# A change to a kernel

A Trainium2 kernel in Tile. Each change is traced through the code before it is run; then its result is given, and at the end why.

## The inputs

From the reference program:

~~~python
D_MODEL = 2048
BATCH = 1
SEQ = 256
DEPTH = 2
CHUNK = 64
EPS = 1e-6
N_EVEN = (DEPTH + 1) // 2
N_ODD = DEPTH // 2
GMLP_BLOCK = 128
A_HEADS = 8
A_HEAD_DIM = D_MODEL // 2 // A_HEADS
D_A = A_HEADS * A_HEAD_DIM
POOL_WINDOWS = (2, 4, 8, 16)
B_GROUPS = len(POOL_WINDOWS)
B_GROUP_DIM = D_MODEL // 2 // B_GROUPS
D_B = B_GROUPS * B_GROUP_DIM
C_HEADS = 16
Q_LORA = 512
KV_LORA = 512
NOPE_DIM = 128
ROPE_DIM = 64
V_DIM = 128
ROPE_THETA = 10000.0
Q_BLOCK = 128
D_FF = -(-8 * D_MODEL // (3 * 256)) * 256
kernel_name = "hybrid_gmlp_pool_mla_stream_trunk"
_drawn_inputs = setup_inputs
def setup_inputs(seed: int = 0) -> dict:
    key = jax.random.key(seed)
    ks = jax.random.split(key, 24)
    f32 = jnp.float32
    def w(k, shape, fan_in):
        return jax.random.normal(k, shape, f32) * (fan_in ** -0.5)
    def gain(k, shape):
        return 1.0 + 0.05 * jax.random.normal(k, shape, f32)
    return {
        'x': jax.random.normal(ks[0], (BATCH, SEQ, D_MODEL), f32),
        'g_mix': gain(ks[1], (DEPTH, D_MODEL)),
        'g_ffn': gain(ks[2], (DEPTH, D_MODEL)),
        'g_final': gain(ks[3], (D_MODEL,)),
        'w_in_ab': w(ks[4], (N_EVEN, D_MODEL, 2 * D_A + D_B), D_MODEL),
        'g_v': gain(ks[5], (N_EVEN, D_A)),
        'w_s': w(ks[6], (N_EVEN, A_HEADS, GMLP_BLOCK, GMLP_BLOCK), GMLP_BLOCK),
        'b_s': 1.0 + 0.1 * jax.random.normal(ks[7], (N_EVEN, A_HEADS, GMLP_BLOCK), f32),
        'w_pool': w(ks[8], (N_EVEN, B_GROUPS, B_GROUP_DIM, B_GROUP_DIM), B_GROUP_DIM),
        'pool_scale': 1.0 + 0.1 * jax.random.normal(ks[9], (N_EVEN, D_B), f32),
        'w_out_ab': w(ks[10], (N_EVEN, D_A + D_B, D_MODEL), D_A + D_B),
        'w_in_c': w(ks[11], (N_ODD, D_MODEL, Q_LORA + KV_LORA + ROPE_DIM), D_MODEL),
        'g_cq': gain(ks[12], (N_ODD, Q_LORA)),
        'g_ckv': gain(ks[13], (N_ODD, KV_LORA)),
        'w_uq': w(ks[14], (N_ODD, Q_LORA, C_HEADS * (NOPE_DIM + ROPE_DIM)), Q_LORA),
        'w_ukv': w(ks[15], (N_ODD, KV_LORA, C_HEADS * (NOPE_DIM + V_DIM)), KV_LORA),
        'w_out_c': w(ks[16], (N_ODD, C_HEADS * V_DIM, D_MODEL), C_HEADS * V_DIM),
        'w_gate': w(ks[17], (DEPTH, D_MODEL, D_FF), D_MODEL),
        'w_up': w(ks[18], (DEPTH, D_MODEL, D_FF), D_MODEL),
        'w_down': w(ks[19], (DEPTH, D_FF, D_MODEL), D_FF),
    }
def setup_inputs(seed=0):
    import zlib
    import numpy as np
    out = dict(_drawn_inputs(seed))
    spreads = {}
    factors = {'g_v': 3.106, 'g_cq': 8.0, 'g_ckv': 6.845}
    for name, (base, spread) in spreads.items():
        noise = np.random.default_rng([zlib.crc32(name.encode()), seed]).standard_normal(out[name].shape)
        drawn = base * np.exp(spread * noise) if base else spread * noise
        out[name] = __import__('jax').numpy.asarray(drawn.astype(out[name].dtype))
    for name, factor in factors.items():
        out[name] = (out[name] * factor).astype(out[name].dtype)
    return out
~~~

## The kernel

This version passes the check below.

~~~python
from contextlib import ExitStack
import concourse.bass as bass
import concourse.tile as tile
from concourse import mybir
from concourse._compat import with_exitstack
from concourse.masks import make_identity
F32 = mybir.dt.float32
F32R = mybir.dt.float32r
AF = mybir.ActivationFunctionType
ALU = mybir.AluOpType
AX = mybir.AxisListType
P = 128
D = 2048
T = 256
KD = D // P
DFF = 5632
NF = DFF // P
PARTS = (4, 4, 3)
SEVEN = (2, 4, 6, 7)
EIGHT = tuple(j for j in range(KD // 2) if j not in SEVEN)
AHEAD = 2
EPS = 1e-6
NH = 16
SM = (128 + 64) ** -0.5
WIN = (2, 4, 8, 16)
SPLIT = 1024
@with_exitstack
def trunk(ctx: ExitStack, tc: tile.TileContext, a: dict, out: bass.AP):
    nc = tc.nc
    pool = lambda name, bufs, **kw: ctx.enter_context(tc.tile_pool(name=name, bufs=bufs, **kw))
    const = pool("const", 1)
    big = pool("big", 1)
    raws = pool("raws", 3)
    whs = pool("whs", 6)
    wls = pool("wls", 6)
    evs = pool("evs", 7)
    stat = pool("stat", 2)
    ps_mm = pool("ps_mm", 4, space=bass.MemoryType.PSUM)
    ps_sm = pool("ps_sm", 4, space=bass.MemoryType.PSUM)
    def stage(**bufs):
        st = ExitStack()
        return st, *(st.enter_context(tc.tile_pool(name=n, bufs=b)) for n, b in bufs.items())
    def ev(shape, dtype=F32):
        return evs.tile([P, *shape], dtype, name="ev")
    x = big.tile([P, 2, D], F32, name="x")
    xs = big.tile([P, KD, 2 * T], F32R, name="xs")
    pending = []
    gains = const.tile([P, a["gains"].shape[1]], F32, name="gains")
    nc.scalar.dma_start(out=gains, in_=a["gains"])
    cnt = const.tile([P, 16], F32, name="cnt")
    g_at = {}
    at = 0
    for name, n in GAINS:
        g_at[name] = at
        at += n
    def gain(name, i):
        return gains[:, g_at[name] + i:g_at[name] + i + 1]
    ones = const.tile([P, P], F32, name="ones")
    nc.vector.memset(ones, 1.0)
    ident = const.tile([P, P], F32, name="ident")
    make_identity(nc, ident)
    mhalf = const.tile([P, 2], F32, name="mhalf")
    nc.vector.memset(mhalf, -0.5)
    half = const.tile([P, 2], F32, name="half")
    nc.vector.memset(half, 0.5)
    warm = const.tile([P, 1], F32, name="warm")
    nc.scalar.activation(out=warm, in_=ones[:, 0:1], func=AF.Gelu_apprx_tanh)
    ps = ps_sm.tile([P, 512], F32, name="sm")
    for _ in range(10):
        nc.tensor.matmul(ps[:, :P], lhsT=ones, rhs=ones, start=True, stop=True)
    def split_weights(src, n):
        raw = raws.tile([P, 2 * SPLIT], F32, name="raw")
        nc.sync.dma_start(out=raw[:, :n], in_=src)
        return split_raw(raw, n)
    def split_raw(raw, n, step=SPLIT):
        parts = []
        for o in range(0, n, step):
            m = min(step, n - o)
            wh = whs.tile([P, SPLIT], F32R, name="wh")
            wl = wls.tile([P, SPLIT], F32R, name="wl")
            nc.scalar.activation(out=wh[:, :m], in_=raw[:, o:o + m], func=AF.Copy)
            nc.vector.tensor_tensor(out=wl[:, :m], in0=raw[:, o:o + m], in1=wh[:, :m].bitcast(F32), op=ALU.subtract)
            parts.append((wh, wl, m))
        return parts
    def column(w, nk, moving):
        ps = ps_mm.tile([P, 2 * T], F32, name="mm")
        k = 0
        for o in range(0, nk * P, 2 * SPLIT):
            n = min(2 * SPLIT, nk * P - o)
            for wh, wl, m in split_weights(w[:, o:o + n], n):
                for j in range(m // P):
                    product(ps, wh[:, j * P:(j + 1) * P], wl[:, j * P:(j + 1) * P], moving[:, k, :], k == 0, k == nk - 1)
                    k += 1
                    if k % 4 == 0:
                        next_pending()
        return ps
    def next_pending(n=1):
        for _ in range(min(n, len(pending))):
            pending.pop(0)()
    def product(ps, wh, wl, mv, first, last):
        if last and not first:
            nc.tensor.matmul(ps[:, :T], lhsT=wl, rhs=mv[:, :T], start=False, stop=False)
            nc.tensor.matmul(ps, lhsT=wh, rhs=mv, start=False, stop=True)
        else:
            nc.tensor.matmul(ps, lhsT=wh, rhs=mv, start=first, stop=False)
            nc.tensor.matmul(ps[:, :T], lhsT=wl, rhs=mv[:, :T], start=False, stop=last)
    def short_product(ps, wh, wl, mv, first, last):
        nc.tensor.matmul(ps[:, :T], lhsT=wh, rhs=mv[:, :T], start=first, stop=False)
        nc.tensor.matmul(ps[:, :T], lhsT=wh, rhs=mv[:, T:], start=False, stop=False)
        nc.tensor.matmul(ps[:, :T], lhsT=wl, rhs=mv[:, :T], start=False, stop=last)
    def columns(w, nk, nm, moving):
        per = (2 * SPLIT) // (nk * P)
        for m0 in range(0, nm, per):
            n = min(per, nm - m0)
            parts = split_weights(w[:, m0 * nk * P:(m0 + n) * nk * P], n * nk * P)
            for i in range(n):
                ps = ps_mm.tile([P, 2 * T], F32, name="mm")
                for k in range(nk):
                    o = (i * nk + k) * P
                    wh, wl, _ = parts[o // SPLIT]
                    s = slice(o % SPLIT, o % SPLIT + P)
                    short_product(ps, wh[:, s], wl[:, s], moving[:, k, :], k == 0, k == nk - 1)
                yield m0 + i, ps[:, :T]
    def gather_halves(ps):
        c = ev([T])
        nc.scalar.activation(out=c, in_=ps[:, T:], func=AF.Copy)
        s = ev([T])
        nc.vector.tensor_tensor(out=s, in0=ps[:, :T], in1=c, op=ALU.add)
        return s
    def split_into(dst, src, scale=None):
        if scale is None:
            nc.scalar.activation(out=dst[:, :T], in_=src, func=AF.Copy)
            nc.vector.tensor_tensor(out=dst[:, T:], in0=src, in1=dst[:, :T].bitcast(F32), op=ALU.subtract)
        else:
            nc.scalar.activation(out=dst[:, :T], in_=src, func=AF.Copy, scale=scale)
            nc.vector.scalar_tensor_tensor(out=dst[:, T:], in0=src, scalar=scale, in1=dst[:, :T].bitcast(F32),
                                           op0=ALU.mult, op1=ALU.subtract)
    def add_square(acc, src, first):
        if first:
            nc.scalar.activation(out=acc, in_=src, func=AF.Square)
        else:
            sq = ev([T])
            nc.scalar.activation(out=sq, in_=src, func=AF.Square)
            nc.vector.tensor_tensor(out=acc, in0=acc, in1=sq, op=ALU.add)
    def rstd_of(accs, n):
        ps = ps_sm.tile([P, 512], F32, name="sm")
        for t in range(2):
            for i, acc in enumerate(accs):
                nc.tensor.matmul(ps[:, t:t + 1], lhsT=acc[:, t * P:(t + 1) * P], rhs=ones[:, 0:1], start=i == 0, stop=i == len(accs) - 1)
        v = stat.tile([P, 2], F32, name="rstd_v")
        nc.vector.tensor_scalar(out=v, in0=ps[:, :2], scalar1=1.0 / n, scalar2=EPS, op0=ALU.mult, op1=ALU.add)
        tok = stat.tile([P, 2], F32, name="rtok")
        nc.gpsimd.tensor_tensor(out=tok, in0=v, in1=mhalf, op=ALU.pow)
        return tok
    def spread(tok):
        ps = ps_sm.tile([P, 512], F32, name="sm")
        for t in range(2):
            nc.tensor.matmul(ps[:, t * P:(t + 1) * P], lhsT=tok[:, t:t + 1].broadcast_to([P, P]), rhs=ident, start=True, stop=True)
        return ps[:, :T]
    def kept(ps, scale=1.0):
        r = qpool.tile([P, T], F32, name="rstd")
        nc.scalar.activation(out=r, in_=ps, func=AF.Copy, scale=scale)
        return r
    def token_product(ps, hi, lo, wh, wl, first, last):
        nc.tensor.matmul(ps, lhsT=hi, rhs=wh, start=first, stop=False)
        nc.tensor.matmul(ps, lhsT=hi, rhs=wl, start=False, stop=False)
        nc.tensor.matmul(ps, lhsT=lo, rhs=wh, start=False, stop=last)
    def block(parts, i):
        wh, wl, _ = parts[i // 2]
        s = slice(i % 2 * 512, i % 2 * 512 + 512)
        return wh[:, s], wl[:, s]
    def token_halves(nk, moving, evict, chunks):
        held = []
        for t in range(2):
            ps = ps_mm.tile([P, 512], F32, name="mm")
            for k in range(nk):
                if t == 0 and k % 4 == 0:
                    held.append(next(chunks))
                hi = moving[:, k, t * P:(t + 1) * P]
                lo = moving[:, k, T + t * P:T + (t + 1) * P]
                token_product(ps, hi, lo, *block(held[k // 4], k % 4), k == 0, k == nk - 1)
            evict(t, ps)
    def token_major(w, k0, nk, blocks, moving, evict, chunks=None):
        for c in blocks:
            pss = [ps_mm.tile([P, 512], F32, name="mm") for _ in range(2)]
            for i in range(0, nk, 4):
                if chunks is None:
                    parts = split_weights(w[c, :, (k0 + i) * 512:(k0 + i + 4) * 512], 2048)
                else:
                    parts = next(chunks)
                for k in range(i, i + 4):
                    wh, wl = block(parts, k - i)
                    for t in range(2):
                        hi = moving[:, k, t * P:(t + 1) * P]
                        lo = moving[:, k, T + t * P:T + (t + 1) * P]
                        token_product(pss[t], hi, lo, wh, wl, k == 0, k == nk - 1)
                next_pending(2)
            evict(c, pss)
    def turned(src, put):
        pt = ps_sm.tile([P, 512], F32, name="sm")
        for j in range(2):
            for t in range(2):
                o = j * T + t * P
                nc.tensor.transpose(pt[:, o:o + P], src(t, j), ident)
        put(pt)
    def into_trunk(w, k0, nk, moving, g, sums, chunks=None, scaled=None):
        def turn(m, src):
            def put(pt):
                for j in range(2):
                    split_into(xs[:, m + j, :], pt[:, j * T:(j + 1) * T], gain(g, m + j))
            def put_pair(pt):
                xg = ev([2, T])
                for j in range(2):
                    nc.scalar.activation(out=xg[:, j, :], in_=pt[:, j * T:(j + 1) * T], func=AF.Copy, scale=gain(g, m + j))
                seven = m // 2 in SEVEN
                if seven:
                    a11, a21, a12, a22 = xg[:, 0, :P], xg[:, 0, P:], xg[:, 1, :P], xg[:, 1, P:]
                    f = ev([3, P])
                    s1, s2, s4 = (f[:, i, :] for i in range(3))
                    nc.vector.tensor_tensor(out=s1, in0=a21, in1=a22, op=ALU.add)
                    nc.vector.tensor_tensor(out=s2, in0=s1, in1=a11, op=ALU.subtract)
                    nc.vector.tensor_tensor(out=a21, in0=a11, in1=a21, op=ALU.subtract)
                    nc.vector.tensor_tensor(out=s4, in0=a12, in1=s2, op=ALU.subtract)
                nc.scalar.activation(out=xs[:, m:m + 2, :T], in_=xg, func=AF.Copy)
                nc.vector.tensor_tensor(out=xs[:, m:m + 2, T:], in0=xg, in1=xs[:, m:m + 2, :T].bitcast(F32), op=ALU.subtract)
                if not seven:
                    return
                q = scaled["forms"][:, SEVEN.index(m // 2), :, :, :]
                nc.scalar.activation(out=q[:, 0, :, :], in_=f, func=AF.Copy)
                nc.vector.tensor_tensor(out=q[:, 1, :, :], in0=f, in1=q[:, 0, :, :].bitcast(F32), op=ALU.subtract)
            turned(src, put_pair if scaled else put)
        def turn_scaled(c):
            xn = []
            def two(m):
                for t in range(2 if m == 0 else 0):
                    e = ev([512])
                    nc.scalar.activation(out=e, in_=x[:, t, c * 512:(c + 1) * 512], func=AF.Copy, scale=scaled["by"][:, t:t + 1])
                    xn.append(e)
                turn(4 * c + m, lambda t, j: xn[t][:, (m + j) * P:(m + j + 1) * P])
            pending.extend([lambda: two(0), lambda: two(2)])
        def evict(c, pss):
            s = slice(c * 512, (c + 1) * 512)
            for t in range(2):
                nc.vector.tensor_tensor(out=x[:, t, s], in0=pss[t], in1=x[:, t, s], op=ALU.add)
            if g is None:
                return
            for t in range(2):
                sq = ev([512])
                nc.scalar.activation(out=sq, in_=x[:, t, s], func=AF.Square, accum_out=sums[:, t, c:c + 1])
            if g == "final":
                for t in range(2):
                    nc.vector.tensor_tensor(out=x[:, t, s], in0=x[:, t, s], in1=gfin[:, s], op=ALU.mult)
            elif scaled is None:
                for m in (4 * c, 4 * c + 2):
                    pending.append(lambda m=m: turn(m, lambda t, j: x[:, t, (m + j) * P:(m + j + 1) * P]))
            elif c == 2:
                scaled["by"], scaled["back"] = trunk_rstd(sums[:, :, :3], 1536, back=True)
                for b in range(3):
                    turn_scaled(b)
            elif c == 3:
                turn_scaled(3)
        if g != "final":
            token_major(w, k0, nk, range(4), moving, evict, chunks)
            return
        def finish(t, ps):
            s = slice(1536, 2048)
            y = x[:, t, s]
            nc.vector.tensor_tensor(out=y, in0=ps, in1=y, op=ALU.add)
            sq = ev([512])
            nc.scalar.activation(out=sq, in_=y, func=AF.Square, accum_out=sums[:, t, 3:4])
            v = stat.tile([P, 1], F32, name="rstd_s")
            nc.vector.tensor_reduce(out=v, in_=sums[:, t, :], axis=AX.X, op=ALU.add)
            nc.vector.tensor_scalar(out=v, in0=v, scalar1=1.0 / D, scalar2=EPS, op0=ALU.mult, op1=ALU.add)
            r = stat.tile([P, 1], F32, name="rtok")
            nc.gpsimd.tensor_tensor(out=r, in0=v, in1=mhalf[:, 0:1], op=ALU.pow)
            for c in (0, 2, 1, 3):
                z = x[:, t, c * 512:(c + 1) * 512]
                if c < 2:
                    nc.scalar.activation(out=z, in_=z, func=AF.Copy, scale=r)
                elif c == 2:
                    nc.vector.tensor_scalar(out=z, in0=z, scalar1=r, scalar2=None, op0=ALU.mult)
                else:
                    nc.vector.scalar_tensor_tensor(out=z, in0=z, scalar=r, in1=gfin[:, s], op0=ALU.mult, op1=ALU.mult)
                nc.sync.dma_start(out=out[:, t, c * 512:(c + 1) * 512], in_=z)
        token_major(w, k0, nk, range(3), moving, evict, chunks)
        token_halves(nk, moving, finish, chunks)
    def trunk_rstd(sums, n=D, back=False):
        v = stat.tile([P, 2], F32, name="rstd_s")
        nc.vector.tensor_reduce(out=v, in_=sums, axis=AX.X, op=ALU.add)
        nc.vector.tensor_scalar(out=v, in0=v, scalar1=1.0 / n, scalar2=EPS, op0=ALU.mult, op1=ALU.add)
        tok = stat.tile([P, 2], F32, name="rtok")
        nc.gpsimd.tensor_tensor(out=tok, in0=v, in1=mhalf, op=ALU.pow)
        if not back:
            return tok
        inv = stat.tile([P, 2], F32, name="rback")
        nc.gpsimd.tensor_tensor(out=inv, in0=v, in1=half, op=ALU.pow)
        return tok, inv
    def hidden():
        return big.tile([P, KD, 2 * T], F32R, name="hid")
    def forms():
        return big.tile([P, len(SEVEN), 2, 3, P], F32R, name="ckv")
    gfin = None
    def token_sums():
        return stat.tile([P, 2, 4], F32, name="tsum")
    vg = big.tile([P, 2, 1024], F32, name="ckv")
    vss = stat.tile([P, 2, 2], F32, name="vss")
    sums = big.tile([P, 8 + KD, T], F32, name="hid")
    acc, sq, xin = sums[:, :4, :], sums[:, 4:8, :], sums[:, 8:, :]
    pss = [[ps_mm.tile([P, 512], F32, name="mm") for t in range(2)] for c in range(2)]
    for k0 in range(0, KD, 2):
        raw = raws.tile([P, 2 * SPLIT], F32, name="raw")
        if k0 == 0:
            for k in range(2):
                nc.sync.dma_start(out=xin[:, k, :], in_=a["x"][:, k, :])
                for c in range(2 * k, 2 * k + 2):
                    nc.sync.dma_start(out=raw[:, c * 512:(c + 1) * 512], in_=a["w_v0"][0][:, c * 512:(c + 1) * 512])
        else:
            nc.sync.dma_start(out=xin[:, k0:k0 + 2, :], in_=a["x"][:, k0:k0 + 2, :])
            nc.sync.dma_start(out=raw, in_=a["w_v0"][k0 // 2])
        step = SPLIT if k0 else 512
        for k in (k0, k0 + 1):
            split_into(xs[:, k, :], xin[:, k, :], gain("mix0", k))
            parts = split_raw(raw[:, (k - k0) * 1024:(k - k0 + 1) * 1024], 1024, step)
            for c in range(2):
                wh, wl, _ = parts[c * 512 // step]
                s = slice(c * 512 % step, c * 512 % step + 512)
                for t in range(2):
                    hi = xs[:, k, t * P:(t + 1) * P]
                    lo = xs[:, k, T + t * P:T + (t + 1) * P]
                    nc.tensor.matmul(pss[c][t], lhsT=hi, rhs=wh[:, s], start=k == 0, stop=False)
                    nc.tensor.matmul(pss[c][t], lhsT=hi, rhs=wl[:, s], start=False, stop=False)
                    nc.tensor.matmul(pss[c][t], lhsT=lo, rhs=wh[:, s], start=False, stop=k == KD - 1)
        if k0 % 4 == 2:
            xk = xin[:, k0 - 2:k0 + 2, :]
            if k0 == 2:
                nc.scalar.activation(out=acc, in_=xk, func=AF.Square)
            else:
                nc.scalar.activation(out=sq, in_=xk, func=AF.Square)
                nc.vector.tensor_tensor(out=acc, in0=acc, in1=sq, op=ALU.add)
    nc.vector.tensor_tensor(out=acc[:, :2, :], in0=acc[:, :2, :], in1=acc[:, 2:, :], op=ALU.add)
    nc.vector.tensor_tensor(out=acc[:, 0, :], in0=acc[:, 0, :], in1=acc[:, 1, :], op=ALU.add)
    rtok = rstd_of([acc[:, 0, :]], D)
    rx = None
    for c in range(2):
        for t in range(2):
            s = slice(c * 512, (c + 1) * 512)
            nc.scalar.activation(out=vg[:, t, s], in_=pss[c][t], func=AF.Gelu_apprx_tanh, scale=rtok[:, t:t + 1])
            sq = ev([512])
            gone = nc.scalar.activation(out=sq, in_=vg[:, t, s], func=AF.Square, accum_out=vss[:, t, c:c + 1])
    with tc.issue_after(gone.ins):
        nc.scalar.dma_start(out=cnt, in_=a["cnt"])
        nc.scalar.dma_start(out=x, in_=a["xt"])
    vv = stat.tile([P, 2], F32, name="vv")
    nc.vector.tensor_tensor(out=vv, in0=vss[:, :, 0], in1=vss[:, :, 1], op=ALU.add)
    nc.vector.tensor_scalar(out=vv, in0=vv, scalar1=1.0 / 1024, scalar2=EPS, op0=ALU.mult, op1=ALU.add)
    vr = stat.tile([P, 2], F32, name="vr")
    nc.gpsimd.tensor_tensor(out=vr, in0=vv, in1=mhalf, op=ALU.pow)
    for t in range(2):
        nc.vector.tensor_scalar(out=vg[:, t, :], in0=vg[:, t, :], scalar1=vr[:, t:t + 1], scalar2=None, op0=ALU.mult)
    PAD = 16
    st, att, qpool = stage(att=1, qpool=2)
    pa = att.tile([P, 2, PAD + T], F32, name="pa")
    pb = att.tile([P, 2, PAD + T], F32, name="pb")
    nc.vector.memset(pa[:, :, :PAD], 0.0)
    nc.vector.memset(pb[:, :, :PAD], 0.0)
    ab = hidden()
    diff = big.tile([P, 4, 2 * T], F32R, name="sums")
    def pool_group(g, z):
        cur, step = z, 1
        for nxt in (pa, pb, pa, pb)[:g + 1]:
            nc.vector.tensor_tensor(out=nxt[:, :, PAD:], in0=cur[:, :, PAD:], in1=cur[:, :, PAD - step:PAD + T - step], op=ALU.add)
            cur, step = nxt, 2 * step
        win = WIN[g]
        d = att.tile([P, 2, T], F32, name="dd")
        nc.vector.scalar_tensor_tensor(out=d, in0=cur[:, :, PAD:], scalar=1.0 / win, in1=z[:, :, PAD:], op0=ALU.mult, op1=ALU.subtract)
        h = stat.tile([P, 2, 16], F32, name="head")
        for i in range(2):
            nc.vector.tensor_tensor(out=h[:, i, :win], in0=cur[:, i, PAD:PAD + win], in1=cnt[:, :win], op=ALU.mult)
            nc.vector.tensor_tensor(out=d[:, i, :win], in0=h[:, i, :win], in1=z[:, i, PAD:PAD + win], op=ALU.subtract)
            split_into(diff[:, 2 * (g % 2) + i, :], d[:, i, :])
    def pool_product(g):
        parts = split_weights(a["w_pool"][:, g * 512:(g + 1) * 512], 512)
        wh, wl, _ = parts[0]
        for i in range(2):
            ps = ps_mm.tile([P, 2 * T], F32, name="mm")
            for k in range(2):
                s = slice((i * 2 + k) * P, (i * 2 + k + 1) * P)
                short_product(ps, wh[:, s], wl[:, s], diff[:, 2 * (g % 2) + k, :], k == 0, k == 1)
            m = 2 * g + i
            split_into(ab[:, 8 + m, :], ps[:, :T], gain("pool", m))
    for g in range(4):
        z = qpool.tile([P, 2, PAD + T], F32, name="qn")
        nc.vector.memset(z[:, :, :PAD], 0.0)
        for i in range(2):
            ps = column(a["w_z0"][2 * g + i], KD, xs)
            if rx is None:
                rx = kept(spread(rtok))
            s = gather_halves(ps)
            nc.vector.tensor_tensor(out=z[:, i, PAD:], in0=s, in1=rx, op=ALU.mult)
        pool_group(g, z)
        if g:
            pool_product(g - 1)
    for m in range(8):
        wb = ev([2, P])
        nc.scalar.dma_start(out=wb, in_=a["w_s"][m])
        nc.gpsimd.memset(wb[64:128, 0, 0:64], 0.0)
        ps = column(a["w_u0"][m], KD, xs)
        if m == 1:
            pool_product(3)
        s = gather_halves(ps)
        nc.vector.tensor_tensor(out=s, in0=s, in1=rx, op=ALU.mult)
        u = ev([T])
        nc.scalar.activation(out=u, in_=s, func=AF.Gelu_apprx_tanh)
        mix = ps_sm.tile([P, 512], F32, name="sm")
        for t in range(2):
            nc.tensor.matmul(mix[:, t * P:(t + 1) * P], lhsT=vg[:, t, m * P:(m + 1) * P], rhs=wb[:, 0, :], start=True, stop=True)
        y = ev([T])
        for t in range(2):
            nc.vector.scalar_tensor_tensor(out=y[:, t * P:(t + 1) * P], in0=mix[:, t * P:(t + 1) * P], scalar=gain("v", m),
                                           in1=wb[:, 1, :], op0=ALU.mult, op1=ALU.add)
        nc.vector.tensor_tensor(out=y, in0=y, in1=u, op=ALU.mult)
        split_into(ab[:, m, :], y)
    st.close()
    sums, scaled = token_sums(), {"forms": forms()}
    into_trunk(a["w_o0"], 0, KD, ab, "ffn0", sums, scaled=scaled)
    def quad_seven(raw):
        sums = big.tile([P, 2048], F32, name="sums")
        sub = lambda out, p, q: nc.vector.tensor_tensor(out=out, in0=p, in1=q, op=ALU.subtract)
        b = [raw[:, i * 512:(i + 1) * 512] for i in range(4)]
        t1, t3, t2, t4 = (sums[:, i * 512:(i + 1) * 512] for i in range(4))
        sub(sums[:, :1024], raw[:, 512:1536], raw[:, :1024])
        parts = split_raw(raw[:, 1024:], 1024)
        nc.vector.tensor_tensor(out=t2, in0=t3, in1=b[0], op=ALU.add)
        sub(t4, b[3], t2)
        parts += split_raw(raw[:, :512], 512)
        parts += split_raw(sums[:, :1024], 1024)
        parts += split_raw(sums[:, 1024:], 1024)
        return dict(zip(("b22", "b21", "b11", "", "t1", "t3", "t2", "t4"), (block(parts, i) for i in range(8))))
    def quad_eight(raw, wl, high):
        parts = split_raw(raw, SPLIT)
        wh = high.tile([P, SPLIT], F32R, name="whx")
        nc.scalar.activation(out=wh, in_=raw[:, SPLIT:], func=AF.Copy)
        parts.append((wh, wl, SPLIT))
        return dict(zip(("b11", "b12", "b22", "b21"), (block(parts, i) for i in range(4))))
    def chunks_of(layer, low, high):
        wgu, wd = a[f"w_gu{layer}"], a[f"w_d{layer}"]
        todo = []
        at = 0
        for n in PARTS:
            for c in range(at, at + n):
                for j in range(KD // 2):
                    todo.append((wgu[c, j], "seven" if j in SEVEN else "eight"))
            for c in range(4):
                for i in range(0, 4 * n, 4):
                    todo.append((wd[c, :, (4 * at + i) * 512:(4 * at + i + 4) * 512], "plain"))
            at += n
        def load(src, kind):
            raw = raws.tile([P, 2 * SPLIT], F32, name="raw")
            nc.sync.dma_start(out=raw, in_=src)
            if kind != "eight":
                return raw, kind, None
            wl = low.tile([P, SPLIT], F32R, name="wlx")
            nc.scalar.activation(out=wl, in_=raw[:, SPLIT:], func=AF.Copy, scale=-1.0)
            nc.gpsimd.dma_start(out=wl, in_=src[:, SPLIT:], accum_op=ALU.add)
            return raw, kind, wl
        def split(raw, kind, wl):
            if kind == "plain":
                return split_raw(raw, 2 * SPLIT)
            return quad_seven(raw) if kind == "seven" else quad_eight(raw, wl, high)
        loaded, ready = [], []
        for n in range(len(todo)):
            while len(ready) <= AHEAD and (todo or loaded):
                while todo and len(loaded) < 2:
                    loaded.append(load(*todo.pop(0)))
                ready.append(split(*loaded.pop(0)))
            yield ready.pop(0)
    def feed_forward(layer, sums, scaled, g_next):
        forms = scaled["forms"]
        f = None
        after = token_sums()
        at = 0
        st, hds, low, high = stage(hds=2, low=2, high=1)
        chunks = chunks_of(layer, low, high)
        copy = lambda ps: (e := ev([512]), nc.scalar.activation(out=e, in_=ps, func=AF.Copy))[0]
        add = lambda out, p, q: nc.vector.tensor_tensor(out=out, in0=p, in1=q, op=ALU.add)
        for part, n in enumerate(PARTS):
            hid = hidden()
            for c in range(n):
                c11, c12, c21, c22 = (ps_mm.tile([P, 512], F32, name="mm") for _ in range(4))
                open_ = set()
                def sum_into(ps, left, right, last):
                    token_product(ps, *left, *right, id(ps) not in open_, last)
                    open_.add(id(ps))
                for j in range(KD // 2):
                    w = next(chunks)
                    lasting = j == KD // 2 - 1
                    x11, x21, x12, x22 = ((xs[:, k, t * P:(t + 1) * P], xs[:, k, T + t * P:T + (t + 1) * P])
                                          for k in (2 * j, 2 * j + 1) for t in range(2))
                    if j not in SEVEN:
                        for xk, bg, bu in (((x11, x21), "b11", "b12"), ((x12, x22), "b21", "b22")):
                            for x_t, pg, pu in ((xk[0], c11, c12), (xk[1], c21, c22)):
                                sum_into(pg, x_t, w[bg], False)
                                sum_into(pu, x_t, w[bu], pu is c22 and xk[0] is x12 and j == EIGHT[-1])
                    else:
                        if j == SEVEN[0]:
                            p1, p6, p5, p7 = (ps_sm.tile([P, 512], F32, name="sm") for _ in range(4))
                        q = forms[:, SEVEN.index(j)]
                        s1, s2, s4 = ((q[:, 0, i, :], q[:, 1, i, :]) for i in range(3))
                        sum_into(c11, x12, w["b21"], lasting)
                        sum_into(c12, s4, w["b22"], lasting)
                        sum_into(p1, x11, w["b11"], lasting)
                        sum_into(p5, s1, w["t1"], lasting)
                        sum_into(p7, x21, w["t3"], lasting)
                        sum_into(c21, x22, w["t4"], lasting)
                        sum_into(p6, s2, w["t2"], lasting)
                    if j == SEVEN[0] - 1:
                        next_pending(len(pending))
                    if j == EIGHT[-1]:
                        e22 = copy(c22)
                if f is None:
                    f = stat.tile([P, 2], F32, name="factor")
                    nc.vector.tensor_tensor(out=f, in0=trunk_rstd(sums), in1=scaled["back"], op=ALU.mult)
                e11, e12, e21, u2 = copy(c11), copy(c12), copy(c21), copy(p6)
                u4 = ev([512])
                add(e11, p1, e11)
                add(u2, p1, u2)
                add(u4, p5, u2)
                add(u2, p7, u2)
                add(e21, u2, e21)
                add(u2, p5, u2)
                add(e12, u4, e12)
                add(e22, u2, e22)
                hd = []
                for t, (g, u) in enumerate(((e11, e12), (e21, e22))):
                    nc.scalar.activation(out=g, in_=g, func=AF.Silu, scale=f[:, t:t + 1])
                    h = hds.tile([P, 512], F32, name="hd")
                    nc.vector.scalar_tensor_tensor(out=h, in0=u, scalar=f[:, t:t + 1], in1=g, op0=ALU.mult, op1=ALU.mult)
                    hd.append(h)
                for m in (0, 2):
                    def put(pt, hid=hid, m=4 * c + m):
                        pair = hid[:, m:m + 2, :]
                        src = pt.rearrange("p (j t) -> p j t", j=2)
                        nc.scalar.activation(out=pair[:, :, :T], in_=src, func=AF.Copy)
                        nc.vector.tensor_tensor(out=pair[:, :, T:], in0=src, in1=pair[:, :, :T].bitcast(F32), op=ALU.subtract)
                    pending.append(lambda m=m, hd=hd, put=put: turned(lambda t, j: hd[t][:, (m + j) * P:(m + j + 1) * P], put))
            final = part == len(PARTS) - 1
            if final and g_next == "final":
                nonlocal gfin
                gfin = big.tile([P, D], F32, name="sums")
                nc.scalar.dma_start(out=gfin, in_=a["g_final"].broadcast_to([P, D]))
            into_trunk(None, 0, 4 * n, hid, g_next if final else None, after, chunks)
            at += n
        st.close()
        return after
    sums = feed_forward(0, sums, scaled, "mix1")
    def rotated(s):
        y = ev([T])
        for f, t in ((slice(0, 64), slice(64, 128)), (slice(64, 128), slice(0, 64))):
            nc.vector.tensor_tensor(out=y[t], in0=s[f], in1=rope_s[f], op=ALU.mult)
        u = ev([T])
        nc.vector.tensor_tensor(out=u, in0=s, in1=rope_c, op=ALU.mult)
        return u, y
    os_ = hidden()
    cq = big.tile([P, 4, 2 * T], F32R, name="sums")
    ckv = big.tile([P, 4, 2 * T], F32R, name="ckv")
    st, att, qpool = stage(att=1, qpool=2)
    rope_c = att.tile([P, T], F32, name="rope_c")
    rope_s = att.tile([P, T], F32, name="rope_s")
    nc.scalar.dma_start(out=rope_c, in_=a["rope_c"])
    nc.scalar.dma_start(out=rope_s, in_=a["rope_s"])
    kz = att.tile([P, 2, T], F32, name="dd")
    nc.vector.memset(kz, 0.0)
    acc_kv = att.tile([P, T], F32, name="pa")
    rx = None
    for m in range(4):
        ps = column(a["w_ckv"][m], KD, xs)
        if m == 0:
            first, tok = ps, trunk_rstd(sums)
            continue
        if m == 1:
            rx = kept(spread(tok))
        for i, p in ((0, first), (1, ps)) if m == 1 else ((m, ps),):
            s = gather_halves(p)
            nc.vector.tensor_tensor(out=s, in0=s, in1=rx, op=ALU.mult)
            split_into(ckv[:, i, :], s, gain("ckv", i))
            add_square(acc_kv, s, i == 0)
    s = gather_halves(column(a["w_kr"], KD, xs))
    nc.vector.tensor_tensor(out=s, in0=s, in1=rx, op=ALU.mult)
    u, y = rotated(s)
    for b in range(4):
        r = slice(32 * b, 32 * b + 32)
        nc.vector.tensor_tensor(out=kz[r, b % 2, :], in0=u[r], in1=y[r], op=ALU.add)
    acc_q = att.tile([P, T], F32, name="pb")
    for m in range(4):
        ps = column(a["w_cq"][m], KD, xs)
        if m == 1:
            rkv_tok = rstd_of([acc_kv], 512)
        if m == 2:
            rkv = kept(spread(rkv_tok))
        s = gather_halves(ps)
        nc.vector.tensor_tensor(out=s, in0=s, in1=rx, op=ALU.mult)
        split_into(cq[:, m, :], s, gain("cq", m))
        add_square(acc_q, s, m == 0)
    kv = big.tile([P, 2 * NH * T], F32, name="xs")
    kn = kv[:, :NH * T].rearrange("p (h t) -> p h t", h=NH)
    vt = kv[:, NH * T:].rearrange("p (t c) -> p t c", t=2)
    for m, ps in columns(a["w_kn"], 4, NH, ckv):
        nc.vector.tensor_tensor(out=kn[:, m, :], in0=ps, in1=rkv, op=ALU.mult)
        if m == 2:
            tok = rstd_of([acc_q], 512)
        if m == 3:
            rqs = kept(spread(tok), SM)
    def evict_v1(c, pss):
        for t in range(2):
            nc.scalar.activation(out=vt[:, t, c * 512:(c + 1) * 512], in_=pss[t], func=AF.Copy, scale=rkv_tok[:, t:t + 1])
    token_major(a["w_v1"], 0, 4, range(4), ckv, evict_v1)
    def scores(h, qn, qr):
        ps = ps_sm.tile([P, 512], F32, name="sm")
        for t in range(2):
            o, n = (0, P) if t == 0 else (P, T)
            q = slice(t * P, (t + 1) * P)
            nc.tensor.matmul(ps[:, o:o + n], lhsT=qn[:, h % 2, q], rhs=kn[:, h, :n], start=True, stop=False)
            nc.tensor.matmul(ps[:, o:o + n], lhsT=qr[:, q], rhs=kz[:, h % 2, :n], start=False, stop=True)
        nc.vector.memset(ps[:64, 64:128], -3.0e38)
        nc.vector.memset(ps[:64, 320:384], -3.0e38)
        mx = stat.tile([P, 2], F32, name="mx")
        nc.vector.tensor_reduce(out=mx[:, 0:1], in_=ps[:, 0:P], axis=AX.X, op=ALU.max, negate=True)
        nc.vector.tensor_reduce(out=mx[:, 1:2], in_=ps[:, P:P + T], axis=AX.X, op=ALU.max, negate=True)
        pr = att.tile([P, 384], F32, name=("pa", "pb")[h % 2])
        sm = stat.tile([P, 2], F32, name="sm")
        nc.scalar.activation(out=pr[:, 0:P], in_=ps[:, 0:P], func=AF.Exp, bias=mx[:, 0:1], accum_out=sm[:, 0:1])
        nc.scalar.activation(out=pr[:, P:384], in_=ps[:, P:384], func=AF.Exp, bias=mx[:, 1:2], accum_out=sm[:, 1:2])
        rs = stat.tile([P, 2], F32, name="rsum")
        nc.vector.reciprocal(out=rs, in_=sm)
        nc.scalar.activation(out=pr[:, 0:P], in_=pr[:, 0:P], func=AF.Copy, scale=rs[:, 0:1])
        nc.scalar.activation(out=pr[:, P:384], in_=pr[:, P:384], func=AF.Copy, scale=rs[:, 1:2])
        return pr
    def transposed(pr):
        pt = ps_sm.tile([P, 512], F32, name="sm")
        for i in range(3):
            nc.tensor.transpose(pt[:, i * P:(i + 1) * P], pr[:, i * P:(i + 1) * P], ident)
        prt = ev([384])
        nc.scalar.activation(out=prt, in_=pt[:, :384], func=AF.Copy)
        return prt
    def values(h, prt):
        o = ps_sm.tile([P, 512], F32, name="sm")
        nc.tensor.matmul(o[:, :T], lhsT=vt[:, 0, h * P:(h + 1) * P], rhs=prt[:, 0:T], start=True, stop=False)
        nc.tensor.matmul(o[:, P:T], lhsT=vt[:, 1, h * P:(h + 1) * P], rhs=prt[:, T:384], start=False, stop=True)
        split_into(os_[:, h, :], o[:, :T])
    q_tiles = columns(a["w_q"], 4, 24, cq)
    queries, probs = {}, {}
    for p in range(10):
        if p < 8:
            qn = qpool.tile([P, 2, T], F32, name="qn")
            qr = qpool.tile([P, T], F32, name="qr")
        prt = {}
        for i in range(3):
            if p < 8:
                m, ps = next(q_tiles)
                if i < 2:
                    nc.vector.tensor_tensor(out=qn[:, i, :], in0=ps, in1=rqs, op=ALU.mult)
                else:
                    s = ev([T])
                    nc.vector.tensor_tensor(out=s, in0=ps, in1=rqs, op=ALU.mult)
                    u, y = rotated(s)
                    nc.vector.tensor_tensor(out=qr, in0=u, in1=y, op=ALU.add)
                    queries[p] = qn, qr
            if i < 2 and p >= 2:
                prt[i] = transposed(probs.pop(2 * p - 4 + i))
            if i < 2 and 1 <= p < 9:
                probs[2 * p - 2 + i] = scores(2 * p - 2 + i, *queries[p - 1])
            if i > 0 and p >= 2:
                values(2 * p - 4 + i - 1, prt[i - 1])
    st.close()
    sums, scaled = token_sums(), {"forms": forms()}
    xs = big.tile([P, KD, 2 * T], F32R, name="xs")
    into_trunk(a["w_o1"], 0, KD, os_, "ffn1", sums, scaled=scaled)
    feed_forward(1, sums, scaled, "final")
GAINS = [("mix0", 16), ("mix1", 16), ("ffn0", 16), ("ffn1", 16), ("v", 8), ("pool", 8), ("cq", 4), ("ckv", 4)]
def _laid_out(i):
    import numpy as np
    def tiles(w):
        k, m = w.shape
        return np.ascontiguousarray(w.reshape(k // P, P, m // P, P).transpose(2, 1, 0, 3))
    def rows(w):
        return np.ascontiguousarray(tiles(w).transpose(1, 0, 2, 3).reshape(P, -1))
    def wide(w):
        k, m = w.shape
        return np.ascontiguousarray(w.reshape(k // P, P, m // 512, 512).transpose(2, 1, 0, 3).reshape(m // 512, P, -1))
    def flat(t):
        return t.reshape(t.shape[0], P, -1)
    def gain(v):
        return v.reshape(-1, P).T
    o = {}
    o["x"] = np.ascontiguousarray(i["x"][0].T.reshape(KD, P, T).transpose(1, 0, 2))
    parts = {"mix0": i["g_mix"][0], "mix1": i["g_mix"][1], "ffn0": i["g_ffn"][0], "ffn1": i["g_ffn"][1],
             "v": i["g_v"][0], "pool": i["pool_scale"][0], "cq": i["g_cq"][0], "ckv": i["g_ckv"][0]}
    o["gains"] = np.ascontiguousarray(np.concatenate([gain(parts[n]) for n, _ in GAINS], axis=1))
    w = i["w_in_ab"][0]
    o["w_u0"], o["w_v0"], o["w_z0"] = flat(tiles(w[:, :1024])), w[:, 1024:2048], flat(tiles(w[:, 2048:]))
    b = np.broadcast_to(i["b_s"][0][:, None, :], (8, P, P))
    o["w_v0"] = np.ascontiguousarray(o["w_v0"].reshape(KD // 2, 2, P, 1024).transpose(0, 2, 1, 3).reshape(KD // 2, P, -1))
    o["w_s"] = np.ascontiguousarray(np.stack([i["w_s"][0].transpose(0, 2, 1), b], axis=2))
    o["w_pool"] = np.ascontiguousarray(np.concatenate([rows(i["w_pool"][0, g]) for g in range(4)], axis=1))
    o["w_o0"] = wide(i["w_out_ab"][0])
    o["g_final"] = i["g_final"][None, :]
    o["xt"] = np.ascontiguousarray(i["x"][0].reshape(2, P, D).transpose(1, 0, 2))
    w = i["w_in_c"][0]
    o["w_cq"], o["w_ckv"] = flat(tiles(w[:, :512])), flat(tiles(w[:, 512:1024]))
    o["w_kr"] = flat(tiles(np.concatenate([w[:, 1024:1056]] * 2 + [w[:, 1056:]] * 2, axis=1)))[0]
    w = i["w_uq"][0].reshape(512, NH, 192)
    cols = []
    for p in range(8):
        cols += [w[:, 2 * p, :128], w[:, 2 * p + 1, :128], *(w[:, h, f:f + 32] for f in (128, 160) for h in (2 * p, 2 * p + 1))]
    o["w_q"] = rows(np.concatenate(cols, axis=1))
    w = i["w_ukv"][0].reshape(512, NH, 256)
    o["w_kn"] = rows(w[:, :, :128].reshape(512, -1))
    o["w_v1"] = wide(w[:, :, 128:].reshape(512, -1))
    o["w_o1"] = wide(i["w_out_c"][0])
    for l in range(2):
        g, u = (i[n][l].reshape(KD // 2, 2, P, DFF // 512, 512) for n in ("w_gate", "w_up"))
        o[f"w_gu{l}"] = np.ascontiguousarray(np.stack([g[:, 0], u[:, 0], u[:, 1], g[:, 1]]).transpose(3, 1, 2, 0, 4)).reshape(DFF // 512, KD // 2, P, -1)
        o[f"w_d{l}"] = wide(i["w_down"][l])
    t = np.arange(T, dtype=np.float32)
    inv = np.float32(10000.0) ** (-np.arange(0, 64, 2, dtype=np.float32) / np.float32(64))
    ang = (t[:, None] * inv[None, :]).astype(np.float32).T
    o["rope_c"] = np.ascontiguousarray(np.tile(np.cos(ang), (4, 1)))
    o["rope_s"] = np.ascontiguousarray(np.concatenate([np.sin(ang)] * 2 + [-np.sin(ang)] * 2))
    o["cnt"] = np.ascontiguousarray(np.broadcast_to(1.0 / np.arange(1, 17, dtype=np.float32), (P, 16)))
    return o
def kernel(**inputs):
    import numpy as np
    import concourse.bacc as bacc
    from concourse.bass_utils import run_bass_kernel_spmd
    laid = _laid_out({k: np.asarray(v) for k, v in inputs.items()})
    nc = bacc.Bacc("TRN2", target_bir_lowering=False, num_devices=1)
    arrays, args = {}, {}
    for name, v in laid.items():
        arrays[f"in_{name}"] = v
        args[name] = nc.dram_tensor(f"in_{name}", v.shape, mybir.dt.from_np(v.dtype), kind="ExternalInput").ap()
    out = nc.dram_tensor("out_0", (P, 2, D), F32, kind="ExternalOutput").ap()
    with tile.TileContext(nc) as tc:
        trunk(tc, args, out)
    r = run_bass_kernel_spmd(nc, [arrays], core_ids=[0])
    y = r.results[0]["out_0"]
    return np.ascontiguousarray(y.transpose(1, 0, 2).reshape(1, T, D))
~~~

## The check

Each version is built for the chip and then run in the instruction-level simulator with its race detector on. The run must end, and the outputs must be finite and agree with the reference within bounds. A version can fail by a data race, a semaphore race, a deadlock, NaN or inf, wrong values, a read of memory that it has not written, or a refusal by the build. The simulator fills memory that was never written with NaN and refuses most reads of bytes that still belong to an earlier tile. Tile gives a tile its slot at its first write; tiles of one tag take their slots in the order in which the code first writes them, while other ready work may be reordered; a deadlock over slots is found when the kernel is built.

## Change 1, to the kernel above

~~~diff
--- before.py
+++ after.py
@@ -15,7 +15,7 @@
 KD = D // P
 DFF = 5632
 NF = DFF // P
-PARTS = (4, 4, 3)
+PARTS = (2,2,2,2,2,1)
 SEVEN = (2, 4, 6, 7)
 EIGHT = tuple(j for j in range(KD // 2) if j not in SEVEN)
 AHEAD = 2
@@ -295,16 +295,17 @@
         inv = stat.tile([P, 2], F32, name="rback")
         nc.gpsimd.tensor_tensor(out=inv, in0=v, in1=half, op=ALU.pow)
         return tok, inv
-    def hidden():
-        return big.tile([P, KD, 2 * T], F32R, name="hid")
+    def hidden(pool, n=KD):
+        return pool.tile([P, n, 2 * T], F32R, name="hid")
     def forms():
         return big.tile([P, len(SEVEN), 2, 3, P], F32R, name="ckv")
     gfin = None
     def token_sums():
         return stat.tile([P, 2, 4], F32, name="tsum")
+    held, held_pool = stage(held=1)
     vg = big.tile([P, 2, 1024], F32, name="ckv")
     vss = stat.tile([P, 2, 2], F32, name="vss")
-    sums = big.tile([P, 8 + KD, T], F32, name="hid")
+    sums = held_pool.tile([P, 8 + KD, T], F32, name="hid")
     acc, sq, xin = sums[:, :4, :], sums[:, 4:8, :], sums[:, 8:, :]
     pss = [[ps_mm.tile([P, 512], F32, name="mm") for t in range(2)] for c in range(2)]
     for k0 in range(0, KD, 2):
@@ -363,7 +364,7 @@
     pb = att.tile([P, 2, PAD + T], F32, name="pb")
     nc.vector.memset(pa[:, :, :PAD], 0.0)
     nc.vector.memset(pb[:, :, :PAD], 0.0)
-    ab = hidden()
+    ab = hidden(held_pool)
     diff = big.tile([P, 4, 2 * T], F32R, name="sums")
     def pool_group(g, z):
         cur, step = z, 1
@@ -423,6 +424,7 @@
     st.close()
     sums, scaled = token_sums(), {"forms": forms()}
     into_trunk(a["w_o0"], 0, KD, ab, "ffn0", sums, scaled=scaled)
+    held.close()
     def quad_seven(raw):
         sums = big.tile([P, 2048], F32, name="sums")
         sub = lambda out, p, q: nc.vector.tensor_tensor(out=out, in0=p, in1=q, op=ALU.subtract)
@@ -479,12 +481,12 @@
         f = None
         after = token_sums()
         at = 0
-        st, hds, low, high = stage(hds=2, low=2, high=1)
+        st, held_pool, hds, low, high = stage(held=1, hds=2, low=3, high=3)
         chunks = chunks_of(layer, low, high)
         copy = lambda ps: (e := ev([512]), nc.scalar.activation(out=e, in_=ps, func=AF.Copy))[0]
         add = lambda out, p, q: nc.vector.tensor_tensor(out=out, in0=p, in1=q, op=ALU.add)
         for part, n in enumerate(PARTS):
-            hid = hidden()
+            hid = hidden(held_pool, 4 * PARTS[0])
             for c in range(n):
                 c11, c12, c21, c22 = (ps_mm.tile([P, 512], F32, name="mm") for _ in range(4))
                 open_ = set()
@@ -560,7 +562,8 @@
         u = ev([T])
         nc.vector.tensor_tensor(out=u, in0=s, in1=rope_c, op=ALU.mult)
         return u, y
-    os_ = hidden()
+    held, held_pool = stage(held=1)
+    os_ = hidden(held_pool)
     cq = big.tile([P, 4, 2 * T], F32R, name="sums")
     ckv = big.tile([P, 4, 2 * T], F32R, name="ckv")
     st, att, qpool = stage(att=1, qpool=2)
@@ -675,6 +678,7 @@
     sums, scaled = token_sums(), {"forms": forms()}
     xs = big.tile([P, KD, 2 * T], F32R, name="xs")
     into_trunk(a["w_o1"], 0, KD, os_, "ffn1", sums, scaled=scaled)
+    held.close()
     feed_forward(1, sums, scaled, "final")
 GAINS = [("mix0", 16), ("mix1", 16), ("ffn0", 16), ("ffn1", 16), ("v", 8), ("pool", 8), ("cq", 4), ("ckv", 4)]
 def _laid_out(i):
~~~

### Trace

1. The hunks, in order.
 - `PARTS` goes from (4, 4, 3) to (2,2,2,2,2,1). It drives the loop in `feed_forward`, the chunk list of `chunks_of` and the `nk` of `into_trunk`.
 - `hidden()` becomes `hidden(pool, n=KD)`, with shape [P, n, 512] F32R and tag "hid".
 - A new pool `held` (1 buffer) opens before `vg`. The early `sums` tile moves there from `big`.
 - `ab` comes from `held_pool`, and `held.close()` follows the `w_o0` product.
 - `feed_forward` opens its own `held=1`, with `low` from 2 to 3 and `high` from 1 to 3. Its `hid` has 8 rows of 512.
 - `os_` comes from a third `held` pool, closed after the `w_o1` product.

2. Names and pool nesting. Does any pool close out of order? First phase: `held` opens, then `att` and `qpool` in `st`; `st.close()` precedes `held.close()`. Attention has the same nesting. In `feed_forward` all four pools belong to one stack. The list `held = []` in `token_halves` is local to that function, so it does not disturb the outer `held`. The parameter `pool` shadows the helper only inside `hidden`. Order closes.

3. Space, in bytes per partition.
 - `const`: 352+64+512+512 and three small tiles padded to 32, 1536.
 - `big` without "hid": 16384+32768+12288+8192 = 69632.
 - `raws`, `whs`, `wls`: 24576 each. `evs`: 7*2048 = 14336. `stat`: twelve tags at 32 and one at 128, two slots, 1024.
 - Base: 160256. The usable space is about 208 KiB.
 - Feed-forward adds 16384 (hid) + 4096 (`hds`) + 12288 + 12288 = 45056, total 205312.
 - Attention adds 32768 + 7168 (`att`) + 8192 (`qpool`) = 48128, total 208384.
 - The first phase adds 32768 + 6400 + 6400 = 45568, total 205824.
 The closest margin is about 4,400 in attention, and all three fit.

4. Does `held.close()` strand a reader of `ab`? The closures left in `pending` after the "ffn0" product are the two of `turn_scaled(3)`. They read `x` and write `ev`, `xs` and `forms`; `ab` is not named in them. The matmuls on `ab` were traced before the close, and Tile's dependencies order reuse of the space behind them. The same holds for `os_`: its readers are the `w_o1` matmuls. Nothing remains open here.

5. Chunk accounting with the new `PARTS`. The sum is 2*5+1 = 11 = DFF/512. For n = 2 the list holds 16 `w_gu` chunks, then for each of four `c` the starts i = 0, 4. `token_major` with nk = 8 takes i = 0, 4, matching. For n = 1 the list holds 8 `w_gu` chunks, then one per `c`; the offset is (40+0)*512 to (40+4)*512, the last of NF = 44 rows. `token_halves` with nk = 4 takes one. Producer and consumer agree. `hid` rows: c = 1, m = 2 gives row 6 and pair 6:8, inside 8 rows.

6. Extra `low` and `high` slots only delay reuse: `wl` is written by `nc.scalar.activation(out=wl...` and then accumulated by the gpsimd DMA, as one tile each time. `whx` is written by one activation before its readers. Engine and memory choices are unaltered.

7. Who writes `hid` before it is read? The only writers are the closures `put`, appended by `pending.append(lambda m=m, hd=hd, put=put: turned(...` at the end of each `c`, two per `c`. They run only in `next_pending`. The call sites live in this phase are `if j == SEVEN[0] - 1: next_pending(len(pending))`, that is j = 1, and `next_pending(2)` in `token_major`, after the k loop of each i.

8. By hand for n = 2.
 - c = 0 ends with two entries, writing rows 0..3. At c = 1, j = 1 they are flushed.
 - c = 1 ends with two entries, for rows 4..7.
 - `into_trunk` with nk = 8: block 0, i = 0 reads rows 0..3, written. `next_pending(2)` then writes rows 4..7. i = 4 reads them.
 So parts 0 to 4 are sound; with n = 4 and 3 the earlier schedule likewise left the last four rows until after i = 0.

9. By hand for the last part, n = 1, layer 0.
 - `hid = hidden(held_pool, 8)` makes a fresh tile.
 - c = 0, j = 1: `pending` holds nothing for this tile, since its own entries do not exist yet.
 - c = 0 ends and appends two entries, for rows 0..1 and 2..3 (m = 0 and 2). No c = 1 exists to flush them at j = 1.
 - `into_trunk(None, 0, 4, hid, "mix1", ...)` calls `token_major`. Block 0, i = 0: `parts = next(chunks)` touches no `pending`. For k = 0..3, `hi = moving[:, k, t * P:(t + 1) * P]` and `lo` feed `token_product`.
 - Only after those 24 matmuls does `next_pending(2)` run the writes.

10. Could something order the writes first? Tile derives dependencies from the order of the code, so these matmuls precede the puts as reads with no writer, and the puts become writes after reads. Could an older tile supply the data? The previous part's `hid` is a different tile in the same single slot, and its rows are part 4's activations; the new tile has had no write when it is read. `into_trunk` has no flush before the call: it only defines closures. In layer 1 the path through `token_major(..., range(3), ...)` has the same first block.

11. Weighing. Space, nesting, chunk counts and indices close. The single fault is certain on every schedule: block 0 of the last part of layer 0 reads rows 0..3 of a `hid` tile before its first write. The simulator refuses bytes that still belong to the earlier tile, so a refused read is expected ahead of any comparison of values. A build refusal of an unplaced tile is the less likely alternative, and finite wrong values would need the stale bytes to be accepted. Forecast: a read of unwritten or foreign memory.

Verdict before the run: it reads memory that it has not written, or goes out of bounds (chance of passing: 3 in 100).

### Result

The version read memory that it had not written, or went out of bounds.

~~~text
RuntimeError: Attempt to read data for sbuf tensor hid_7328 (id: 1248) accessed memory that's potentially conflicting with
  - hid_6321 (line 299, id: 1071)
~~~

## Trying a fix

Step 9 found this: `hid_7328` is likely the one-column part's tile, read in block 0 before its puts, with `hid_6321` the preceding part's tile in the single slot. Rows 0..3 must be queued before `into_trunk`; a flush there keeps `PARTS`, both layers covered.

~~~diff
--- before.py
+++ after.py
@@ -551,4 +551,6 @@
                 gfin = big.tile([P, D], F32, name="sums")
                 nc.scalar.dma_start(out=gfin, in_=a["g_final"].broadcast_to([P, D]))
+            if n == 1:
+                next_pending(len(pending))
             into_trunk(None, 0, 4 * n, hid, g_next if final else None, after, chunks)
             at += n
~~~

With n = 1 the flush traces both puts, rows 0..3, before the first `token_product`, so Tile makes the matmuls wait for them. Parts with n = 2 keep their order. Block 0 then finds an empty list; the "mix1" turns still leave two entries, which `column` runs at k = 4 and 8, before rows 12..15 are read. No tile is added. A fault hidden later, in attention or layer 1, is the remaining risk, and looks small. Chance of passing: 90 in 100.

The patched version passed the check.

The pass confirms that tracing the puts before `into_trunk` cures the fault; the patched version was not run on a chip. The flush orders only rows block 0 reads at once, so the change stays whole. Against "must be queued before `into_trunk`": `pending.append` has already queued them, and they need only run before the first read. By the code, a flush in `token_major`, ahead of the k loop when `nk` is 4, would also serve (not run).

## Why change 1 failed

The rule is in the code: a `hid` row is written only when a `put` closure leaves `pending`, so that must come before `token_major` reads the row. In the passing kernel the smallest n is 3, and the flush at j = 1 of c = 1 protected rows 0..3.

A chip would be harmed (not run): in each layer, columns 0 to 511 of the last part's contribution would be made from the preceding part's rows 0..3.

The trace in hindsight. The forecast before the first run was right, by the real cause. Steps 9 and 10 decided it and hold. The recount gives the same 24 matmuls, sum of 11, row offset 40 of 44, base 160256 and totals 205312, 208384 and 205824. The failing run settles that the build accepts the unwritten read and that the simulator objects first, which step 11 left open. The patched version's pass bears out the space, nesting and chunk counts of steps 2 to 5 as well. That the failing read lies in layer 0 remains likely: the message prints tile names, ids and line 299, where `hidden` makes every such tile, but no layer.

To carry over. When a loop's trip counts change around deferred writes, run the smallest count by hand and check that each row's write is flushed before its first read; here a part with a single `c` had no following iteration to flush it.
